# Hybrid three-branch attention with gated mixing, output projection and layer norm

A Trainium2 kernel in Tile, and a series of changes to it. Each change is traced through the code, then its result is given.

The kernel streams 512-column weight blocks from `ws` in the order of `weight_stream`, splits each into a float32r `hi` and `lo` part on ScalarE and VectorE, and forms every weight product from three float32r matmuls on TensorE. One Python loop walks the stream: each step prepares the block two steps ahead, issues its own matmuls (the last eight steps leave theirs to the closing loops), then runs the tasks registered with `at` in order of their number. Attention for the three kinds of head is spread over these tasks, with scores, transposes and values in the five-buffer `att` tag of PSUM and the streamed input projections in the three-buffer `acc` tag. Gated branches are then summed into `ys`, projected by `out_step`, added to the scaled input in `zr` and normalized by `norm`. The code runs under `tc.manual_schedule()`, while Tile assigns slots at first writes and supplies the waits between engines.

## The inputs

The reference program's inputs, by name, type and shape:

~~~text
x: float32 [1, 512, 2048]
w_in: float32 [1, 2048, 11528]
b_in: float32 [1, 11528]
swa_sinks: float32 [1, 8]
w_branch_fox: float32 [1, 512, 2048]
w_branch_swa: float32 [1, 512, 2048]
w_branch_moba: float32 [1, 512, 2048]
w_out: float32 [1, 2048, 2048]
ln_gain: float32 [1, 2048]
ln_bias: float32 [1, 2048]
~~~

## The kernel

This version passes the check below.

~~~python
from contextlib import ExitStack
import concourse.bass as bass
import concourse.tile as tile
from concourse import mybir
from concourse._compat import with_exitstack
from concourse.masks import make_identity
F32 = mybir.dt.float32
F32R = mybir.dt.float32r
AF = mybir.ActivationFunctionType
ALU = mybir.AluOpType
P = 128
S = 512
D = 2048
KD = D // P
NH = 8
HD = 64
NEG = -1.0e30
ALPHA = 2.0 ** 0.25
LN_EPS = 1e-5
FOX_Q, FOX_K, FOX_V, FOX_Z, FOX_F = 0, 512, 1024, 1536, 2048
SWA_Q, SWA_K, SWA_V, SWA_Z = 2056, 2568, 2696, 2824
MOBA_Q, MOBA_K, MOBA_V, MOBA_Z = 3336, 3848, 4360, 4872
GATES = (5384, 7432, 9480)
def tile_columns():
    cols = []
    for p in range(4):
        cols += [FOX_Q + P * p, FOX_K + P * p, FOX_Z + P * p]
    cols.append(SWA_K)
    for p in range(4):
        cols += [SWA_Q + P * p, SWA_Z + P * p]
    for p in range(4):
        cols += [MOBA_Q + P * p, MOBA_K + P * p, MOBA_Z + P * p]
    for dt in range(KD):
        cols += [g + P * dt for g in GATES]
    return cols
WARM = 10
V_CHUNKS = (
    ((FOX_V, 320), (FOX_F, 4)),
    ((FOX_V + 320, 192), (SWA_V, 128), (FOX_F + 4, 4)),
)
NV = 324
def weight_stream():
    ids = []
    t = 0
    def proj(n):
        nonlocal t
        for _ in range(n):
            ids.extend(("h", t, c) for c in range(4))
            t += 1
    proj(12)
    proj(1)
    for p in range(4):
        proj(2)
        if p % 2 == 1:
            ids.extend(("v", p // 2, g) for g in range(8))
    proj(12)
    proj(3)
    for dt in range(KD):
        if dt + 1 < KD:
            proj(3)
        ids.extend(("b", dt, b) for b in range(3))
    ids.extend(("o", ec, k) for ec in range(4) for k in range(KD))
    return ids
@with_exitstack
def hybrid_kernel(ctx: ExitStack, tc: tile.TileContext, a: dict, out: bass.AP):
    nc = tc.nc
    ctx.enter_context(nc.allow_low_precision("float32 operands split exactly into float32r parts"))
    PS = bass.MemoryType.PSUM
    psum = ctx.enter_context(tc.tile_pool(name="psum", bufs=1, space=PS))
    keep = ctx.enter_context(tc.tile_pool(name="keep", bufs=1))
    stage = ctx.enter_context(tc.tile_pool(name="stage", bufs=3))
    ozy = ctx.enter_context(tc.tile_pool(name="ozy", bufs=12))
    att_ctx = ExitStack()
    const = att_ctx.enter_context(tc.tile_pool(name="const", bufs=1))
    work = att_ctx.enter_context(tc.tile_pool(name="work", bufs=2))
    ctx.enter_context(tc.manual_schedule())
    def acc_tile(name):
        return psum.tile([P, S], F32, tag="acc", name=name, bufs=3)
    def att_tile(name):
        return psum.tile([P, S], F32, tag="att", name=name, bufs=5)
    def split(raw, hi, lo):
        nc.scalar.activation(hi, raw, AF.Copy)
        nc.vector.tensor_sub(lo, raw, hi.bitcast(F32))
    ids = weight_stream()
    raws, parts = {}, {}
    held = {}
    tasks = {}
    def at(i, order, f, *args):
        tasks.setdefault(i, []).append((order, len(tasks.get(i, ())), f, args))
    def load(j):
        if 2 * j < len(ids) and j not in raws:
            raws[j] = stage.tile([P, 1024], F32, tag="raw", name="raw")
            nc.sync.dma_start(raws[j], a["ws"][j])
    def prepare(i):
        if i >= len(ids) or i in parts:
            return None
        load(i // 2)
        raw = raws[i // 2][:, (i % 2) * S:(i % 2 + 1) * S]
        if i in held:
            hi, lo = held[i]
        else:
            hi = stage.tile([P, S], F32R, tag="hi", name="hi")
            lo = stage.tile([P, S], F32R, tag="lo", name="lo")
        parts[i] = (hi, lo)
        nc.scalar.activation(hi, raw, AF.Copy)
        def lower():
            nc.vector.tensor_sub(lo, raw, hi.bitcast(F32))
            load(i // 2 + 1)
            load(i // 2 + 2)
        return lower
    xh = keep.tile([P, KD, S], F32R, tag="bigh", name="xh")
    xl = keep.tile([P, KD, S], F32R, tag="bigl", name="xl")
    bT = keep.tile([P, 81], F32, name="bT")
    sinkc = const.tile([P, NH], F32, name="sinkc")
    nsink = const.tile([P, NH], F32, name="nsink")
    vfox = const.tile([P, 4, NH, P], F32R, tag="v", name="vfox")
    vswa = const.tile([P, 4, 2, P], F32R, name="vswa")
    flog = const.tile([P, 4, NH], F32, name="flog")
    xraw, vraw, vparts = {}, {}, {}
    def load_x(k):
        xraw[k] = ozy.tile([P, S], F32, tag="ozy", name="xraw")
        nc.sync.dma_start(xraw[k], a["xT"][k])
    def load_v(n):
        vraw[n] = stage.tile([P, 1024], F32, tag="raw", name="rawv")
        if n == 0:
            nc.sync.dma_start(vraw[n][:, :NV], a["wv"][n][:, :NV])
            load_x(0)
            nc.sync.dma_start(vraw[n][:, NV:2 * NV], a["wv"][n][:, NV:])
        else:
            nc.sync.dma_start(vraw[n][:, :2 * NV], a["wv"][n])
    def prepare_v(n):
        hi = stage.tile([P, S], F32R, tag="hi", name="hi")
        lo = stage.tile([P, S], F32R, tag="lo", name="lo")
        split(vraw[n // 2][:, (n % 2) * NV:(n % 2 + 1) * NV], hi[:, :NV], lo[:, :NV])
        if n == 0:
            for c in (slice(0, 256), slice(256, S)):
                nc.vector.tensor_copy(xh[:, 0, c], xraw[0][:, c])
                nc.vector.tensor_sub(xl[:, 0, c], xraw[0][:, c], xh[:, 0, c].bitcast(F32))
        elif n < KD:
            split(xraw[n], xh[:, n], xl[:, n])
        vparts[n] = (hi, lo)
    load_v(0)
    for k in range(1, 4):
        load_x(k)
    load_v(1)
    warm = stage.tile([P, S], F32R, tag="hi", name="warm")
    nc.vector.memset(warm.bitcast(F32), 0.0)
    wacc = att_tile("warm")
    for n in range(WARM):
        nc.tensor.matmul(wacc, warm[:, :P], warm, start=True, stop=True)
    ident = const.tile([P, P], F32, name="ident")
    make_identity(nc, ident)
    tri = work.tile([P, S], F32, tag="L", name="tri", bufs=3)
    nc.gpsimd.memset(tri, 8.0)
    nc.gpsimd.affine_select(tri, tri, pattern=[[1, S]], compare_op=ALU.is_ge, fill=0.0, base=0,
                            channel_multiplier=-1)
    causal = const.tile([P, P], F32, name="causal")
    nc.gpsimd.memset(causal, 0.0)
    nc.gpsimd.affine_select(causal, causal, pattern=[[-1, P]], compare_op=ALU.is_ge, fill=8 * NEG, base=0,
                            channel_multiplier=1)
    band = const.tile([P, 256], F32, name="band")
    nc.gpsimd.iota(band, pattern=[[1, 256]], base=-P, channel_multiplier=-1,
                   allow_small_or_imprecise_dtypes=True)
    nc.gpsimd.affine_select(band, band, pattern=[[-1, 256]], compare_op=ALU.is_ge, fill=NEG, base=P,
                            channel_multiplier=1)
    nc.gpsimd.affine_select(band, band, pattern=[[1, 256]], compare_op=ALU.is_ge, fill=NEG, base=-1,
                            channel_multiplier=-1)
    nc.gpsimd.dma_start(bT, a["bT"])
    nc.gpsimd.dma_start(sinkc, a["sinks"].to_broadcast([P, NH]))
    vb = [work.tile([P, NV], F32, tag="vb", name="vb0", bufs=1),
          work.tile([P, S], F32, tag="T", name="vb1")[:, :NV]]
    for j in range(2):
        nc.gpsimd.dma_start(vb[j], a["bv"][j:j + 1].to_broadcast([P, NV]))
    vacc = [[acc_tile(f"va{i}") for i in range(3)] + [att_tile("va3")], None]
    def v_evac(ps, st, dests):
        raw = work.tile([P, S], F32, tag="tmp", name="vraw", bufs=3)
        nc.vector.tensor_add(raw[:, :NV], vacc[ps][st][:, :NV], vb[ps])
        for dst, h0, nh, c0 in dests:
            if dst is flog:
                nc.gpsimd.tensor_copy(flog[:, st, h0:h0 + nh], raw[:, c0:c0 + nh])
                continue
            r = raw[:, c0:c0 + HD * nh].rearrange("p (h d) -> p h d", d=HD)
            nc.scalar.activation(dst[:, st, h0:h0 + nh, :HD], r, AF.Copy)
            nc.vector.tensor_sub(dst[:, st, h0:h0 + nh, HD:], r,
                                 dst[:, st, h0:h0 + nh, :HD].bitcast(F32))
    def forget_bias():
        nlf = const.tile([P, 32], F32, name="nlf")
        fl = flog.rearrange("p a b -> p (a b)")
        t0 = const.tile([P, 32], F32, name="t0")
        t1 = const.tile([P, 32], F32, name="t1")
        t2 = const.tile([P, 32], F32, name="t2")
        nc.vector.scalar_tensor_tensor(t0, fl, -1.0, fl, op0=ALU.mult, op1=ALU.max)
        nc.scalar.activation(t0, t0, AF.Exp, scale=-1.0)
        nc.vector.tensor_scalar(t1, t0, 2.0, None, op0=ALU.add)
        nc.vector.reciprocal(t1, t1)
        nc.vector.tensor_mul(t0, t0, t1)
        nc.vector.tensor_mul(t1, t0, t0)
        nc.vector.tensor_scalar(t2, t1, 2.0 / 15.0, 2.0 / 13.0, op0=ALU.mult, op1=ALU.add)
        for c in (11, 9, 7, 5, 3, 1):
            nc.vector.tensor_mul(t2, t2, t1)
            nc.vector.tensor_scalar(t2, t2, 2.0 / c, None, op0=ALU.add)
        nc.vector.tensor_mul(t2, t2, t0)
        nc.vector.tensor_scalar(t1, fl, 0.0, None, op0=ALU.min)
        nc.vector.tensor_sub(nlf, t2, t1)
        return nlf
    def running_sum(nlf):
        csum = att_tile("csum")
        for st in range(4):
            nc.tensor.matmul(csum[:NH, st * P:], nlf[:, st * NH:(st + 1) * NH], tri[:, :S - st * P],
                             start=(st == 0), stop=(st == 3))
        rows = work.tile([P, S], F32, tag="tmp", name="rows", bufs=3)
        nc.vector.tensor_copy(rows[:NH], csum[:NH])
        nc.sync.dma_start(a["scratch"], rows[:NH])
    def v_step(n):
        ps, k = divmod(n, KD)
        wh, wl = (v[:, :NV] for v in vparts.pop(n))
        for st in range(4):
            o = vacc[ps][st][:, :NV]
            lx = slice(st * P, (st + 1) * P)
            nc.tensor.matmul(o, xh[:, k, lx], wh, start=(k == 0), stop=False)
            nc.tensor.matmul(o, xl[:, k, lx], wh, start=False, stop=False)
            nc.tensor.matmul(o, xh[:, k, lx], wl, start=False, stop=(k == KD - 1))
    fox_dests = ([(vfox, 0, 5, 0), (flog, 0, 4, 320)],
                 [(vfox, 5, 3, 0), (vswa, 0, 2, 192), (flog, 4, 4, 320)])
    for n in range(2):
        prepare_v(n)
    for n in range(2 * KD):
        if n + 4 < KD:
            load_x(n + 4)
        if n % 2 == 0 and n // 2 + 2 < KD:
            load_v(n // 2 + 2)
        if n + 2 < 2 * KD:
            prepare_v(n + 2)
        else:
            prepare(n + 2 - 2 * KD)()
        if n == KD:
            vacc[1] = [att_tile(f"vc{i}") for i in range(4)]
        v_step(n)
        if n == 4:
            nc.vector.tensor_scalar(nsink, sinkc, -1.0, None, op0=ALU.mult)
        if KD + 1 <= n < KD + 5:
            v_evac(0, n - KD - 1, fox_dests[0])
    halves = (slice(0, HD), slice(HD, P))
    def q_upper(acc, t, res):
        for e in range(2):
            qs = work.tile([P, S], F32R, tag="qs", name="qs", bufs=3)
            nc.scalar.activation(qs[halves[e]], acc[halves[e]], AF.Identity, bias=bT[halves[e], t:t + 1])
            res.append(qs)
    def q_lower(acc, t, res):
        for e, qs in enumerate(res):
            mine, other = halves[e], halves[1 - e]
            nc.vector.scalar_tensor_tensor(qs[other], acc[mine], bT[mine, t:t + 1], qs[mine].bitcast(F32),
                                           op0=ALU.add, op1=ALU.subtract)
    def k_upper(acc, t, res):
        for e in range(2):
            kh = work.tile([P, S], F32R, tag="kh", name="kh", bufs=3)
            for o in halves:
                nc.scalar.activation(kh[o], acc[halves[e]], AF.Identity, bias=bT[halves[e], t:t + 1])
            res.append((kh, work.tile([P, S], F32R, tag="kl", name="kl", bufs=3)))
    def k_lower(acc, t, res):
        for e, (kh, kl) in enumerate(res):
            mine = halves[e]
            for o in halves:
                nc.vector.scalar_tensor_tensor(kl[o], acc[mine], bT[mine, t:t + 1], kh[mine].bitcast(F32),
                                               op0=ALU.add, op1=ALU.subtract)
    def z_gate(acc, t, res):
        sg = keep.tile([P, S], F32, tag="sig", name="sg", bufs=3)
        nc.scalar.activation(sg, acc, AF.Sigmoid, bias=bT[:, t:t + 1])
        res.append(sg)
    def z_silu(acc, t, res):
        ot = ozy.tile([P, S], F32, tag="ozy", name="ot")
        nc.vector.scalar_tensor_tensor(ot, acc, bT[:, t:t + 1], res[0], op0=ALU.add, op1=ALU.mult)
        res[0] = ot
    def table_for(kind, h, env):
        if kind == "fox":
            row = env["table"] = work.tile([P, S], F32, tag="row", name="row")
            nc.sync.dma_start(row, a["scratch"][h:h + 1].to_broadcast([P, S]))
            return
        w = 256 if kind == "swa" else S
        env["table"] = work.tile([P, S], F32, tag="T", name="table")
        nc.gpsimd.tensor_scalar(env["table"][:, :w], band if kind == "swa" else dist_env["dist"],
                                2.0 ** (-(h + 1)), 8.0, op0=ALU.mult, op1=ALU.mult)
    def unit_scores(kind, h, i, env, u):
        if i == 0:
            env["pth"] = work.tile([P, 13, P], F32R, tag="pth", name="pth")
            env["ptl"] = work.tile([P, 13, P], F32R, tag="ptl", name="ptl")
        u["k0"] = max(i - 1, 0) if kind == "swa" else 0
        u["n"] = (i + 1 - u["k0"]) * P
        ks = slice(u["k0"] * P, (i + 1) * P)
        qs, (kh, kl) = env["q"][env["e"]], env["k"][env["g"]]
        qi = qs[:, i * P:(i + 1) * P]
        s = u["s"] = att_tile("s")[:, :u["n"]]
        nc.tensor.matmul(s, qi, kh[:, ks], start=True, stop=False)
        nc.tensor.matmul(s, qi, kl[:, ks], start=False, stop=True)
    def unit_max(kind, h, i, env, u):
        n = u["n"]
        w = 256 if kind == "swa" else S
        full = work.tile([P, S], F32, tag="L", name="lt", bufs=3)
        lt = u["lt"] = full[:, :n]
        st = work.tile([P, 4], F32, tag="st", name="st", bufs=4)
        init = nsink[:, h:h + 1] if kind == "swa" else 3.0e38
        if kind == "fox":
            if i == 0:
                env["edge"] = work.tile([P, 4, P], F32, tag="T", name="edge")
                nc.vector.tensor_add(env["edge"], env["table"].rearrange("p (b c) -> p b c", c=P),
                                     causal[:, None, :].to_broadcast([P, 4, P]))
            else:
                nc.vector.tensor_tensor_reduce(lt[:, :n - P], u["s"][:, :n - P], env["table"][:, :n - P], -0.125,
                                               init, ALU.add, ALU.min, st[:, 2:3])
                init = st[:, 2:3]
            nc.vector.tensor_tensor_reduce(lt[:, n - P:], u["s"][:, n - P:], env["edge"][:, i], -0.125, init,
                                           ALU.add, ALU.min, st[:, 0:1])
        else:
            nc.vector.tensor_tensor_reduce(lt, u["s"], env["table"][:, w - n:w], -0.125, init, ALU.add, ALU.min,
                                           st[:, 0:1])
        if kind == "swa":
            nc.gpsimd.tensor_copy(full[:, n:n + 1], nsink[:, h:h + 1])
        u["full"], u["st"] = full, st
    def unit_exp(kind, h, i, env, u):
        full, st = u["full"], u["st"]
        m = u["n"] + 1 if kind == "swa" else u["n"]
        nc.scalar.activation(full[:, :m], full[:, :m], AF.Exp, bias=st[:, 0:1], scale=-1.0,
                             accum_out=st[:, 1:2])
    def unit_norm(kind, h, i, env, u):
        lt, st = u["lt"], u["st"]
        nc.vector.reciprocal(st[:, 3:4], st[:, 1:2])
        nc.gpsimd.tensor_scalar(lt, lt, st[:, 3:4], 1.0, op0=ALU.mult, op1=ALU.mult)
    def unit_turn(kind, h, i, env, u):
        pt = u["pt"] = att_tile("pt").rearrange("p (b c) -> p b c", c=P)
        for b in range(u["n"] // P):
            nc.tensor.transpose(pt[:, b], u["lt"][:, b * P:(b + 1) * P], ident)
    def cells(kind, i, u):
        nb = u["n"] // P
        return slice(i + u["k0"], i + u["k0"] + nb) if kind == "swa" else slice(i, i + 3 * nb - 2, 3)
    def unit_upper(kind, h, i, env, u):
        nc.scalar.activation(env["pth"][:, cells(kind, i, u)], u["pt"][:, :u["n"] // P], AF.Copy)
    def unit_lower(kind, h, i, env, u):
        c = cells(kind, i, u)
        nc.vector.tensor_sub(env["ptl"][:, c], u["pt"][:, :u["n"] // P], env["pth"][:, c].bitcast(F32))
    def head_values(kind, h, env):
        o = env["o"] = att_tile("o")
        for kb in range(4):
            q1 = min(kb + 2, 4) if kind == "swa" else 4
            cell = 2 * kb if kind == "swa" else 4 * kb
            for m, pp in enumerate((env["pth"], env["ptl"])):
                nc.tensor.matmul(o[:, kb * P:q1 * P], env["v"][:, kb, env["vh"]], pp[:, cell:cell + q1 - kb],
                                 start=(kb == 0 and m == 0), stop=(kb == 3 and m == 1), skip_group_check=True)
    def head_low(kind, h, env):
        mine = halves[env["e"]]
        env["t"] = work.tile([P, S], F32, tag="tmp", name="otmp", bufs=3)
        nc.scalar.activation(env["t"][mine], env["o"][HD:], AF.Copy)
    def head_out(kind, h, env):
        mine, o, ot, t = halves[env["e"]], env["o"], env["z"][0], env["t"]
        nc.vector.tensor_add(t[mine], o[:HD], t[mine])
        nc.gpsimd.tensor_tensor(out=ot[mine], in0=t[mine], in1=ot[mine], op=ALU.mult)
    oz = []
    def plan_pair(kind, p, base, spacing, q, k, z, v):
        oz.append(z)
        for e in range(2):
            h = 2 * p + e
            g = p // 2 if kind == "swa" else e
            env = {"q": q, "k": k, "z": z, "v": v, "vh": g if kind == "swa" else h, "e": e, "g": g}
            first = base + int(4 * e * spacing)
            at(first - (4 if kind == "fox" else 0), 0, table_for, kind, h, env)
            for i in range(4):
                s = base + int((4 * e + i) * spacing)
                u = {}
                a_ = (kind, h, i, env, u)
                at(s, 8, unit_scores, *a_)
                at(s + 1, 0, unit_max, *a_)
                at(s + 1, 5, unit_exp, *a_)
                at(s + 2, 1, unit_norm, *a_)
                at(s + 3, 8, unit_turn, *a_)
                at(s + 4, 1, unit_upper, *a_)
                at(s + 4, 6, unit_lower, *a_)
            at(s + 6, 8, head_values, kind, h, env)
            at(s + 7, 2, head_low, kind, h, env)
            at(s + 7, 7, head_out, kind, h, env)
        return s + 7
    where = {}
    for i, (kind, t, c) in enumerate(ids):
        where.setdefault((kind, t), i)
    accs, ends = {}, {}
    def proj_step(i):
        _, t, c = ids[i]
        if c == 0:
            accs[t] = acc_tile(f"h{t}")
        hi, lo = parts.pop(i)
        for j in range(4):
            k, cc = 4 * c + j, slice(j * P, (j + 1) * P)
            nc.tensor.matmul(accs[t], hi[:, cc], xh[:, k], start=(k == 0), stop=False)
            nc.tensor.matmul(accs[t], hi[:, cc], xl[:, k], start=False, stop=False)
            nc.tensor.matmul(accs[t], lo[:, cc], xh[:, k], start=False, stop=(k == KD - 1))
        if c == 3:
            for d, order, f, res in ends[t]:
                at(i + d, order, f, accs[t], t, res)
    mv_acc = {}
    def mv_step(i):
        _, hf, g = ids[i]
        if g == 0:
            mv_acc[hf] = [acc_tile(f"mv{hf}{j}") for j in range(2)]
            b = work.tile([P, NV], F32, tag="vb", name="vbm", bufs=1)[:, :256]
            nc.gpsimd.dma_start(b, a["bm"][hf:hf + 1].to_broadcast([P, 256]))
            mv_acc["b", hf] = b
        hi, lo = parts.pop(i)
        for j in range(2):
            k, cc = 2 * g + j, slice(j * 256, (j + 1) * 256)
            for st in range(4):
                o = mv_acc[hf][st // 2][:, (st % 2) * 256:(st % 2 + 1) * 256]
                lx = slice(st * P, (st + 1) * P)
                nc.tensor.matmul(o, xh[:, k, lx], hi[:, cc], start=(k == 0 and st % 2 == 0), stop=False,
                                 skip_group_check=True)
                nc.tensor.matmul(o, xl[:, k, lx], hi[:, cc], start=False, stop=False, skip_group_check=True)
                nc.tensor.matmul(o, xh[:, k, lx], lo[:, cc], start=False, stop=(k == KD - 1),
                                 skip_group_check=True)
        if g == 7:
            for st in range(4):
                at(i + 1 + st // 2, 3, mv_evac, hf, st)
    vm = {}
    def mv_evac(hf, st):
        if hf == 0 and st == 0:
            vm["v"] = const.tile([P, 4, NH, P], F32R, tag="v", name="vmoba")
        raw = work.tile([P, S], F32, tag="tmp", name="mraw", bufs=3)
        nc.vector.tensor_add(raw[:, :256], mv_acc[hf][st // 2][:, (st % 2) * 256:(st % 2 + 1) * 256],
                             mv_acc["b", hf])
        r = raw[:, :256].rearrange("p (h d) -> p h d", d=HD)
        d = vm["v"][:, st, 4 * hf:4 * hf + 4]
        nc.scalar.activation(d[:, :, :HD], r, AF.Copy)
        nc.vector.tensor_sub(d[:, :, HD:], r, d[:, :, :HD].bitcast(F32))
    def evac(t, res, *steps):
        ends[t] = [(*x, res) for x in steps]
    Q = ((1, 2, q_upper), (2, 2, q_lower))
    K = ((1, 2, k_upper), (2, 2, k_lower))
    Z = ((1, 3, z_gate), (2, 3, z_silu))
    t = 0
    last_att = 0
    for p in range(4):
        q, k, z = [], [], []
        evac(t, q, *Q)
        evac(t + 1, k, *K)
        evac(t + 2, z, *Z)
        plan_pair("fox", p, where["h", t + 1] + 3 + 4, 1.5, q, k, z, vfox)
        t += 3
    kv = []
    evac(t, kv, *K)
    t += 1
    for p in range(4):
        q, z = [], []
        evac(t, q, *Q)
        evac(t + 1, z, *Z)
        plan_pair("swa", p, where["h", t] + 3 + 4, 1.0 if p % 2 == 0 else 1.5, q, kv, z, vswa)
        t += 2
    class Lazy:
        def __getitem__(self, ix):
            return vm["v"][ix]
    dist_env = {}
    def make_dist():
        dist = work.tile([P, S], F32, tag="row", name="dist")
        nc.gpsimd.iota(dist, pattern=[[1, S]], base=-384, channel_multiplier=-1,
                       allow_small_or_imprecise_dtypes=True)
        nc.gpsimd.affine_select(dist, dist, pattern=[[-1, S]], compare_op=ALU.is_ge, fill=NEG, base=384,
                                channel_multiplier=1)
        dist_env["dist"] = dist
    at(where["h", t], 0, make_dist)
    for p in range(4):
        q, k, z = [], [], []
        evac(t, q, *Q)
        evac(t + 1, k, *K)
        evac(t + 2, z, *Z)
        last_att = plan_pair("moba", p, where["h", t + 1] + 3 + 4, 1.5 if p < 3 else 1.25, q, k, z, Lazy())
        t += 3
    gate0 = t
    mix_ctx = ExitStack()
    box = {}
    sigs, ys = {}, {}
    def open_mix():
        att_ctx.close()
        mix = box["mix"] = mix_ctx.enter_context(tc.tile_pool(name="mix", bufs=1))
        box["ozh"] = mix.tile([P, 12, S], F32R, name="ozh")
        box["ozl"] = mix.tile([P, 12, S], F32R, name="ozl")
    def split_oz(j):
        split(oz[j][0], box["ozh"][:, j], box["ozl"][:, j])
    def gate_evac(acc, t, res):
        dt = (t - gate0) // 3
        if dt % 2 == 0:
            sg = keep.tile([P, S], F32, tag="sig", name="sig", bufs=3)
        else:
            sg = box["mix"].tile([P, S], F32, tag="sig", name="sig", bufs=3)
        nc.scalar.activation(sg, acc, AF.Sigmoid, bias=bT[:, t:t + 1])
        sigs[t - gate0] = sg
    for g in range(48):
        evac(gate0 + g, None, (1, 3, gate_evac))
    def branch_step(i):
        _, dt, b = ids[i]
        br = att_tile("br")
        hi, lo = parts.pop(i)
        oh, ol = box["ozh"], box["ozl"]
        for kt in range(4):
            cc = slice(kt * P, (kt + 1) * P)
            mm = [(hi, oh), (hi, ol), (lo, oh)]
            for n, (w, o) in enumerate(mm):
                nc.tensor.matmul(br, w[:, cc], o[:, 4 * b + kt], start=(kt == 0 and n == 0),
                                 stop=(kt == 3 and n == 2))
        at(i + 1, 3, branch_evac, dt, b, br)
    def branch_evac(dt, b, br):
        if b == 0:
            if dt < 12:
                ys[dt] = ozy.tile([P, S], F32, tag="ozy", name="y")
            else:
                ys[dt] = box["mix"].tile([P, S], F32, tag="y", name="y", bufs=4)
        y, sg = ys[dt], sigs[3 * dt + b]
        if b == 0:
            nc.vector.tensor_mul(y, br, sg)
        else:
            nc.vector.tensor_mul(sg, br, sg)
            nc.vector.tensor_add(y, y, sg)
    yb = {}
    def split_y(dt):
        if dt == 0:
            yb["h"] = keep.tile([P, KD, S], F32R, tag="bigh", name="yh")
            yb["l"] = keep.tile([P, KD, S], F32R, tag="bigl", name="yl")
        split(ys[dt], yb["h"][:, dt], yb["l"][:, dt])
    zr, stats = [], []
    def open_last():
        mix_ctx.close()
        last = box["last"] = ctx.enter_context(tc.tile_pool(name="last", bufs=1))
        for st in range(4):
            zr.append(last.tile([P, D], F32, name=f"z{st}"))
            nc.gpsimd.dma_start(zr[st], a["xn"][st])
            stats.append(last.tile([P, 5 if st == 3 else 4, 6], F32, name=f"stats{st}"))
        for n in ("ln_gain", "ln_bias"):
            box[n] = last.tile([P, D], F32, name=n)
            nc.gpsimd.dma_start(box[n], a[n].to_broadcast([P, D]))
        box["eps"] = last.tile([P, 1], F32, name="epst")
        nc.vector.memset(box["eps"], LN_EPS)
        for n in range(8):
            held[where["o", 3] + 8 + n] = tuple(last.tile([P, S], F32R, name=f"w{x}{n}") for x in "hl")
    oacc = {}
    def out_mm(st, k, hi, lo, half=None):
        sl = slice(st * P, (st + 1) * P)
        o = oacc[st]
        if half is not None:
            cs = slice(half * 256, (half + 1) * 256)
            o, hi, lo = oacc[3 + half][:, :256], hi[:, cs], lo[:, cs]
        nc.tensor.matmul(o, yb["h"][:, k, sl], hi, start=(k == 0), stop=False)
        nc.tensor.matmul(o, yb["l"][:, k, sl], hi, start=False, stop=False)
        nc.tensor.matmul(o, yb["h"][:, k, sl], lo, start=False, stop=(k == KD - 1))
    def residual(ec, st, acc):
        z = zr[st][:, ec * S:(ec + 1) * S]
        nc.vector.scalar_tensor_tensor(z, z, ALPHA, acc, op0=ALU.mult, op1=ALU.add)
        nc.vector.bn_stats(stats[st][:, ec], z)
    def out_step(i):
        _, ec, k = ids[i]
        if k == 0:
            for st in range(4):
                oacc[st] = acc_tile(f"o{ec}{st}") if ec % 2 == 0 and st < 3 else att_tile(f"o{ec}{st}")
            if ec == 3:
                oacc[4] = acc_tile("o34")
        if ec == 3 and k >= 8:
            return
        hi, lo = parts.pop(i)
        for st in range(3 if ec == 3 else 4):
            out_mm(st, k, hi, lo)
        if ec == 3:
            out_mm(3, k, hi, lo, 0)
            out_mm(3, k, hi, lo, 1)
        if k == KD - 1:
            for st in range(4):
                at(i + 1, 1, residual, ec, st, oacc[st])
    def norm(st):
        mv = box["last"].tile([P, 5], F32, tag="mv", name="mv", bufs=2)
        nc.vector.bn_aggr(mv[:, 0:2], stats[st].rearrange("p a b -> p (a b)"))
        nc.scalar.activation(mv[:, 2:3], mv[:, 1:2], AF.Sqrt, bias=box["eps"])
        nc.vector.reciprocal(mv[:, 3:4], mv[:, 2:3])
        nc.vector.scalar_tensor_tensor(mv[:, 4:5], mv[:, 0:1], -1.0, mv[:, 3:4], op0=ALU.mult, op1=ALU.mult)
        for c in ((2, 0, 3, 1) if st < 3 else (2, 0, 1, 3)):
            cs = slice(c * S, (c + 1) * S)
            z, g, b = zr[st][:, cs], box["ln_gain"][:, cs], box["ln_bias"][:, cs]
            if c < 2 or (c, st) == (3, 3):
                nc.vector.scalar_tensor_tensor(z, z, mv[:, 0:1], g, op0=ALU.subtract, op1=ALU.mult)
                nc.vector.scalar_tensor_tensor(z, z, mv[:, 3:4], b, op0=ALU.mult, op1=ALU.add)
            else:
                nc.scalar.activation(z, z, AF.Identity, bias=mv[:, 4:5], scale=mv[:, 3:4])
                nc.gpsimd.tensor_tensor(out=z, in0=z, in1=g, op=ALU.mult)
                nc.gpsimd.tensor_tensor(out=z, in0=z, in1=b, op=ALU.add)
            nc.sync.dma_start(out[st * P:(st + 1) * P, cs], z)
    for st in range(4):
        at(st, 3, v_evac, 1, st, fox_dests[1])
    nl = {}
    at(4, 4, lambda: nl.update(n=forget_bias()))
    at(6, 8, lambda: running_sum(nl["n"]))
    mix0 = last_att + 1
    at(mix0, 0, open_mix)
    for j in range(12):
        at(mix0 + j // 3, 4, split_oz, j)
    b0 = where["b", 0]
    assert mix0 + 4 <= b0 + 2 and mix0 <= where["h", gate0 + 3] + 4, (mix0, b0)
    o0 = where["o", 0]
    for j in range(12):
        at(where["b", 14] + 1 + j // 2, 4, split_y, j)
    for j in range(12, 16):
        at(o0 + 1 + (j - 12), 4, split_y, j)
    at(o0 + 5, 4, open_last)
    step = {"h": proj_step, "v": mv_step, "b": branch_step, "o": out_step}
    for i in range(len(ids)):
        assert i in parts
        lower = prepare(i + 2)
        if lower:
            at(i, 2, lower)
        step[ids[i][0]](i)
        for _, _, f, args in sorted(tasks.pop(i, ()), key=lambda x: x[:2]):
            f(*args)
    first = where["o", 3] + 8
    for st in range(3):
        for n in range(8):
            out_mm(st, 8 + n, *parts[first + n])
        residual(3, st, oacc[st])
        norm(st)
    for c in range(2):
        for n in range(8):
            out_mm(3, 8 + n, *parts[first + n], c)
        z = zr[3][:, 3 * S + c * 256:3 * S + (c + 1) * 256]
        nc.vector.scalar_tensor_tensor(z, z, ALPHA, oacc[3 + c][:, :256], op0=ALU.mult, op1=ALU.add)
        nc.vector.bn_stats(stats[3][:, 3 + c], z)
    norm(3)
    assert not tasks, tasks
def kernel(x, w_in, b_in, swa_sinks, w_branch_fox, w_branch_swa, w_branch_moba, w_out, ln_gain, ln_bias):
    import numpy as np
    import concourse.bacc as bacc
    from concourse.bass_utils import run_bass_kernel_spmd
    x, w, b = np.asarray(x)[0], np.asarray(w_in)[0], np.asarray(b_in)[0]
    cols = tile_columns()
    arrays = {}
    def put(name, v):
        arrays[name] = np.ascontiguousarray(v)
    put("xT", x.T.reshape(KD, P, S))
    put("xn", x.reshape(4, P, D))
    wb = np.stack([np.asarray(v)[0] for v in (w_branch_fox, w_branch_swa, w_branch_moba)])
    wo = np.asarray(w_out)[0]
    def block(kind, t, c):
        if kind == "h":
            v = w[c * S:(c + 1) * S, cols[t]:cols[t] + P].reshape(4, P, P)
        elif kind == "v":
            n = MOBA_V + 256 * t
            v = w[c * 256:(c + 1) * 256, n:n + 256].reshape(2, P, 256)
        elif kind == "b":
            v = wb[c, :, t * P:(t + 1) * P].reshape(4, P, P)
        else:
            v = wo[c * P:(c + 1) * P, t * S:(t + 1) * S].reshape(1, P, S)
        return v.transpose(1, 0, 2).reshape(P, S)
    ids = weight_stream()
    put("ws", np.stack([np.concatenate([block(*i), block(*j)], axis=1) for i, j in zip(ids[::2], ids[1::2])]))
    put("bT", np.stack([b[c:c + P] for c in cols], axis=1))
    wv = [np.concatenate([w[:, c:c + m] for c, m in segs], axis=1) for segs in V_CHUNKS]
    put("wv", np.concatenate([v.reshape(KD // 2, 2, P, NV).transpose(0, 2, 1, 3).reshape(KD // 2, P, 2 * NV)
                              for v in wv]))
    put("bv", np.stack([np.concatenate([b[c:c + m] for c, m in segs]) for segs in V_CHUNKS]))
    put("bm", b[MOBA_V:MOBA_V + 512].reshape(2, 256))
    put("sinks", np.asarray(swa_sinks))
    put("ln_gain", np.asarray(ln_gain))
    put("ln_bias", np.asarray(ln_bias))
    nc = bacc.Bacc("TRN2", target_bir_lowering=False, num_devices=1)
    aps = {n: nc.dram_tensor(f"in_{n}", v.shape, F32, kind="ExternalInput").ap() for n, v in arrays.items()}
    aps["scratch"] = nc.dram_tensor("forget_rows", (NH, S), F32, kind="Internal").ap()
    out = nc.dram_tensor("out", (S, D), F32, kind="ExternalOutput").ap()
    with tile.TileContext(nc) as tc:
        hybrid_kernel(tc, aps, out)
    r = run_bass_kernel_spmd(nc, [{f"in_{n}": v for n, v in arrays.items()}], core_ids=[0])
    return r.results[0]["out"].reshape(1, S, D)
~~~

## The check

Each version is built for the chip and then run in the instruction-level simulator with its race detector on. The run must end, and the outputs must be finite and agree with the reference within bounds. A version can fail by a data race (a PSUM bank conflict among them), a semaphore race, a deadlock, NaN or inf, wrong values, a read of memory that it has not written, or a refusal by the build. The simulator fills memory that was never written with NaN and refuses most reads of bytes that still belong to an earlier tile. Tile gives a tile its slot at its first write; tiles of one tag take their slots in the order in which the code first writes them, while other ready work may be reordered; a deadlock over slots is found when the kernel is built.

## Change 1, to the kernel above

This one passes the check and is taken as given; a later change starts from it.

~~~diff
--- before.py
+++ after.py
@@ -555,7 +555,7 @@
             for st in range(4):
                 oacc[st] = acc_tile(f"o{ec}{st}") if ec % 2 == 0 and st < 3 else att_tile(f"o{ec}{st}")
             if ec == 3:
-                oacc[4] = acc_tile("o34")
+                oacc[4] = att_tile("o34")
         if ec == 3 and k >= 8:
             return
         hi, lo = parts.pop(i)
~~~

## Change 2, to the kernel above

~~~diff
--- before.py
+++ after.py
@@ -33,7 +33,7 @@
     for dt in range(KD):
         cols += [g + P * dt for g in GATES]
     return cols
-WARM = 10
+WARM = 7
 V_CHUNKS = (
     ((FOX_V, 320), (FOX_F, 4)),
     ((FOX_V + 320, 192), (SWA_V, 128), (FOX_F + 4, 4)),
@@ -567,23 +567,44 @@
         if k == KD - 1:
             for st in range(4):
                 at(i + 1, 1, residual, ec, st, oacc[st])
-    def norm(st):
+    def norm(st, middle=None):
+        last = st == 3
+        cut = 1536 if last else 1024
         mv = box["last"].tile([P, 5], F32, tag="mv", name="mv", bufs=2)
         nc.vector.bn_aggr(mv[:, 0:2], stats[st].rearrange("p a b -> p (a b)"))
         nc.scalar.activation(mv[:, 2:3], mv[:, 1:2], AF.Sqrt, bias=box["eps"])
+        g, b, z, rows = box["ln_gain"], box["ln_bias"], zr[st], out[st * P:(st + 1) * P]
+        def first(cs):
+            nc.vector.scalar_tensor_tensor(z[:, cs], z[:, cs], mv[:, 0:1], g[:, cs], op0=ALU.subtract, op1=ALU.mult)
+        def second(cs):
+            nc.vector.scalar_tensor_tensor(z[:, cs], z[:, cs], mv[:, 3:4], b[:, cs], op0=ALU.mult, op1=ALU.add)
+        left = [slice(c, c + S) for c in range(0, cut, S)]
+        first(left[0])
         nc.vector.reciprocal(mv[:, 3:4], mv[:, 2:3])
         nc.vector.scalar_tensor_tensor(mv[:, 4:5], mv[:, 0:1], -1.0, mv[:, 3:4], op0=ALU.mult, op1=ALU.mult)
-        for c in ((2, 0, 3, 1) if st < 3 else (2, 0, 1, 3)):
-            cs = slice(c * S, (c + 1) * S)
-            z, g, b = zr[st][:, cs], box["ln_gain"][:, cs], box["ln_bias"][:, cs]
-            if c < 2 or (c, st) == (3, 3):
-                nc.vector.scalar_tensor_tensor(z, z, mv[:, 0:1], g, op0=ALU.subtract, op1=ALU.mult)
-                nc.vector.scalar_tensor_tensor(z, z, mv[:, 3:4], b, op0=ALU.mult, op1=ALU.add)
-            else:
-                nc.scalar.activation(z, z, AF.Identity, bias=mv[:, 4:5], scale=mv[:, 3:4])
-                nc.gpsimd.tensor_tensor(out=z, in0=z, in1=g, op=ALU.mult)
-                nc.gpsimd.tensor_tensor(out=z, in0=z, in1=b, op=ALU.add)
-            nc.sync.dma_start(out[st * P:(st + 1) * P, cs], z)
+        for c in range(cut, D, S):
+            cs = slice(c, c + S)
+            nc.scalar.activation(z[:, cs], z[:, cs], AF.Identity, bias=mv[:, 4:5], scale=mv[:, 3:4])
+            nc.gpsimd.tensor_tensor(out=z[:, cs], in0=z[:, cs], in1=g[:, cs], op=ALU.mult)
+            nc.gpsimd.tensor_tensor(out=z[:, cs], in0=z[:, cs], in1=b[:, cs], op=ALU.add)
+        for cs in left[1:]:
+            first(cs)
+        if middle:
+            second(left[0])
+            middle()
+            left = left[1:]
+            for cs in left:
+                second(cs)
+            nc.sync.dma_start(rows[:, :cut], z[:, :cut])
+        else:
+            for cs in left[:2]:
+                second(cs)
+            nc.sync.dma_start(rows[:, :2 * S], z[:, :2 * S])
+            for cs in left[2:]:
+                second(cs)
+        if last:
+            nc.sync.dma_start(rows[:, 2 * S:cut], z[:, 2 * S:cut])
+        nc.sync.dma_start(rows[:, cut:], z[:, cut:])
     for st in range(4):
         at(st, 3, v_evac, 1, st, fox_dests[1])
     nl = {}
@@ -611,17 +632,20 @@
         for _, _, f, args in sorted(tasks.pop(i, ()), key=lambda x: x[:2]):
             f(*args)
     first = where["o", 3] + 8
+    def residual_half(c):
+        z = zr[3][:, 3 * S + c * 256:3 * S + (c + 1) * 256]
+        nc.vector.scalar_tensor_tensor(z, z, ALPHA, oacc[3 + c][:, :256], op0=ALU.mult, op1=ALU.add)
+        nc.vector.bn_stats(stats[3][:, 3 + c], z)
     for st in range(3):
         for n in range(8):
             out_mm(st, 8 + n, *parts[first + n])
+        if st == 2:
+            for c in range(2):
+                for n in range(8):
+                    out_mm(3, 8 + n, *parts[first + n], c)
         residual(3, st, oacc[st])
-        norm(st)
-    for c in range(2):
-        for n in range(8):
-            out_mm(3, 8 + n, *parts[first + n], c)
-        z = zr[3][:, 3 * S + c * 256:3 * S + (c + 1) * 256]
-        nc.vector.scalar_tensor_tensor(z, z, ALPHA, oacc[3 + c][:, :256], op0=ALU.mult, op1=ALU.add)
-        nc.vector.bn_stats(stats[3][:, 3 + c], z)
+        norm(st, (lambda: residual_half(0)) if st == 2 else None)
+    residual_half(1)
     norm(3)
     assert not tasks, tasks
 def kernel(x, w_in, b_in, swa_sinks, w_branch_fox, w_branch_swa, w_branch_moba, w_out, ln_gain, ln_bias):
~~~

The change cuts `WARM` to 7, rewrites `norm` with regrouped steps and stores, and moves the last row tile's matmuls and first half residual earlier. Two things are to be checked: whether both `residual_half` calls write `stats[3]` and `zr[3]` before `norm(3)` reads them, and whether every column of `zr[st]` is normalized exactly once before its store for each `cut` and `middle`.

`norm(2, ...)` receives the lambda, and its `if middle:` branch runs `second(left[0])` and then `middle()`. That call is `residual_half(0)`, which updates `zr[3][:, 1536:1792]` and writes `stats[3][:, 3]`. `residual_half(1)` follows the loop and covers columns 1792 to 2047 and record 4. Records 0 to 2 come from the residuals of `ec` 0 to 2. The matmuls for `k` 8 to 15 into `oacc[3]` and `oacc[4]` are written before both calls and use weights already in `parts`. All five records therefore exist when `norm(3)` runs `bn_aggr`.

For `st` 0 to 2, `cut` is 1024: `left` is two slices, and the ScalarE and GpSimd loop takes 1024 and 1536. Each slice of `left` passes once through `first` and once through `second`, with or without `middle`, before the store of `[:, :1024]`; `rows[:, cut:]` stores the rest. For `st == 3`, `cut` is 1536: `left` has three slices, stored as `[:, :1024]` and `[:, 1024:1536]`, and the loop handles 1536 alone. Every column is normalized once and stored once.

Verdict: it passes the check.

Result: the version passed the check.

## Change 3, to the kernel above

~~~diff
--- before.py
+++ after.py
@@ -566,7 +566,7 @@
             out_mm(3, k, hi, lo, 1)
         if k == KD - 1:
             for st in range(4):
-                at(i + 1, 1, residual, ec, st, oacc[st])
+                at(i + 1 + st // 2, 3, residual, ec, st, oacc[st])
     def norm(st):
         mv = box["last"].tile([P, 5], F32, tag="mv", name="mv", bufs=2)
         nc.vector.bn_aggr(mv[:, 0:2], stats[st].rearrange("p a b -> p (a b)"))
~~~

The residuals of row tiles 2 and 3 move one step later, and all four now run at order 3, after `lower`. Two things are to be checked: whether the `acc` slot for `oacc[4]` is freed by a `residual` that waits on no later matmul, and whether the `lower` calls now ahead of each `residual` wait only on matmuls that can already finish.

Let f be `where["o", 3]`. The `acc` tag has three slots, held at step f by the `ec == 2` tiles of row tiles 0 to 2, so `oacc[4]` needs the one that `residual(2, 0, ...)` releases. That residual has `st // 2 == 0` and runs at step f, order 3. Ahead of it on VectorE is the step's `lower`, for block f+2. Its `hi` and `lo` take the slots of block f-1, whose readers are the matmuls of step f-1. The residual's own input also ended at step f-1. Both finish before the first matmul into `oacc[4]`, so the slot is released.

`residual(2, 2, ...)` and `residual(2, 3, ...)` run at step f+1 behind the `lower` of block f+3. That `lower` needs the `hi` and `lo` slots of block f, read by the matmuls of step f, the ones into `oacc[4]` included. Those get their slot from `residual(2, 0, ...)`, which stands earlier on VectorE. The order is residual 0, matmuls of step f, `lower` of f+3, residuals 2 and 3, and it contains no circle.

Verdict: it passes the check.

Result: the version passed the check.

## Change 4, on top of change 1

~~~diff
--- before.py
+++ after.py
@@ -566,7 +566,7 @@
             out_mm(3, k, hi, lo, 1)
         if k == KD - 1:
             for st in range(4):
-                at(i + 1, 1, residual, ec, st, oacc[st])
+                at(i + 1 + st // 2, 3, residual, ec, st, oacc[st])
     def norm(st):
         mv = box["last"].tile([P, 5], F32, tag="mv", name="mv", bufs=2)
         nc.vector.bn_aggr(mv[:, 0:2], stats[st].rearrange("p a b -> p (a b)"))
~~~

The residuals of row tiles 2 and 3 move one step later, and all four run after `lower`, while `oacc[4]` uses the `att` tag. Two things are to be checked: whether `residual(2, 3, ...)` can free the slot for `oacc[4]` without waiting on a matmul into it, and whether each `lower` queued ahead gets its `hi` slot without needing that same matmul.

Let f be `where["o", 3]`. At step f the five `att` slots are held by the `ec == 2` tile of row tile 3 and by `oacc[0]` to `oacc[3]`. The second half of `out_mm(3, ...)` writes `oacc[4]`, a sixth tile, so its first matmul waits for `residual(2, 3, ...)`. With `st // 2 == 1` that residual is registered for step f+1 at order 3. It needs no result from `oacc[4]`, but its place on VectorE is behind the order-2 `lower` of block f+3.

That `lower` reads the `hi` of block f+3. The three `hi` slots hold blocks f, f+1 and f+2, and the `hi` of block f is released only when the matmuls of step f that read it are done, those into `oacc[4]` included.

The Trainium skill, "TensorE: Matmul & The Clock Gate", makes VectorE's queue strict FIFO and matmuls start in program order. So the matmul waits for `residual(2, 3, ...)`, the residual for `lower`, `lower` for `hi`, and `hi` for that matmul. The `raw` loads behind `lower` stop as well, and nothing proceeds.

Verdict: it deadlocks.

Result: the version deadlocked.

~~~text
DeadlockException: Deadlock detected!
Tile raw_11089 (needed by I-11090, InstDMACopy from kernel.py::93) is waiting for a slot of tag 'raw' (without tag= or offset=, a tile's tag is its name) of pool 'stage' (bufs=3); all of that tag's slots are held by raw_10965, raw_10999, raw_11041.
Tile hi_11047 (needed by I-11049, InstActivation from kernel.py::105) is waiting for a slot of tag 'hi' (without tag= or offset=, a tile's tag is its name) of pool 'stage' (bufs=3); all of that tag's slots are held by hi_10983, hi_11001, hi_11017.
Tile o34_11024 (needed by I-11037, InstMatmult from kernel.py::545) is waiting for a slot of tag 'att' of pool 'psum' (bufs=5); all of that tag's slots are held by o23_10739, o30_11020, o31_11021, o32_11022, o33_11023.
[cut]
~~~

## Change 5, to the kernel above

~~~diff
--- before.py
+++ after.py
@@ -33,7 +33,7 @@
     for dt in range(KD):
         cols += [g + P * dt for g in GATES]
     return cols
-WARM = 10
+WARM = 7
 V_CHUNKS = (
     ((FOX_V, 320), (FOX_F, 4)),
     ((FOX_V + 320, 192), (SWA_V, 128), (FOX_F + 4, 4)),
@@ -150,9 +150,10 @@
         nc.tensor.matmul(wacc, warm[:, :P], warm, start=True, stop=True)
     ident = const.tile([P, P], F32, name="ident")
     make_identity(nc, ident)
-    tri = work.tile([P, S], F32, tag="L", name="tri", bufs=3)
-    nc.gpsimd.memset(tri, 8.0)
-    nc.gpsimd.affine_select(tri, tri, pattern=[[1, S]], compare_op=ALU.is_ge, fill=0.0, base=0,
+    ones = work.tile([P, S], F32, tag="L", name="ones", bufs=3)
+    nc.gpsimd.memset(ones, 8.0)
+    tri = work.tile([P, S], F32R, tag="L", name="tri", bufs=3)
+    nc.gpsimd.affine_select(tri, ones, pattern=[[1, S]], compare_op=ALU.is_ge, fill=0.0, base=0,
                             channel_multiplier=-1)
     causal = const.tile([P, P], F32, name="causal")
     nc.gpsimd.memset(causal, 0.0)
@@ -202,14 +203,19 @@
         nc.vector.tensor_mul(t2, t2, t0)
         nc.vector.tensor_scalar(t1, fl, 0.0, None, op0=ALU.min)
         nc.vector.tensor_sub(nlf, t2, t1)
-        return nlf
-    def running_sum(nlf):
+        pair = work.tile([P, 4, P], F32R, tag="L", name="pair", bufs=3)
+        nc.gpsimd.memset(pair.bitcast(F32), 0.0)
+        n3 = nlf.rearrange("p (a b) -> p a b", b=NH)
+        nc.scalar.activation(pair[:, :, :NH], n3, AF.Copy)
+        nc.vector.tensor_sub(pair[:, :, 32:32 + NH], n3, pair[:, :, :NH].bitcast(F32))
+        return pair
+    def running_sum(pair):
         csum = att_tile("csum")
         for st in range(4):
-            nc.tensor.matmul(csum[:NH, st * P:], nlf[:, st * NH:(st + 1) * NH], tri[:, :S - st * P],
-                             start=(st == 0), stop=(st == 3))
+            nc.tensor.matmul(csum[:, st * P:], pair[:, st], tri[:, :S - st * P], start=(st == 0), stop=(st == 3))
         rows = work.tile([P, S], F32, tag="tmp", name="rows", bufs=3)
-        nc.vector.tensor_copy(rows[:NH], csum[:NH])
+        nc.scalar.activation(rows[:NH], csum[32:32 + NH], AF.Copy)
+        nc.vector.tensor_add(rows[:NH], csum[:NH], rows[:NH])
         nc.sync.dma_start(a["scratch"], rows[:NH])
     def v_step(n):
         ps, k = divmod(n, KD)
@@ -567,7 +573,9 @@
         if k == KD - 1:
             for st in range(4):
                 at(i + 1, 1, residual, ec, st, oacc[st])
-    def norm(st):
+    def norm(st, middle=None):
+        last = st == 3
+        cut = 1536 if last else 1024
         mv = box["last"].tile([P, 5], F32, tag="mv", name="mv", bufs=2)
         nc.vector.bn_aggr(mv[:, 0:2], stats[st].rearrange("p a b -> p (a b)"))
         nc.scalar.activation(mv[:, 2:3], mv[:, 1:2], AF.Sqrt, bias=box["eps"])
@@ -611,17 +619,20 @@
         for _, _, f, args in sorted(tasks.pop(i, ()), key=lambda x: x[:2]):
             f(*args)
     first = where["o", 3] + 8
+    def residual_half(c):
+        z = zr[3][:, 3 * S + c * 256:3 * S + (c + 1) * 256]
+        nc.vector.scalar_tensor_tensor(z, z, ALPHA, oacc[3 + c][:, :256], op0=ALU.mult, op1=ALU.add)
+        nc.vector.bn_stats(stats[3][:, 3 + c], z)
     for st in range(3):
         for n in range(8):
             out_mm(st, 8 + n, *parts[first + n])
+        if st == 2:
+            for c in range(2):
+                for n in range(8):
+                    out_mm(3, 8 + n, *parts[first + n], c)
         residual(3, st, oacc[st])
-        norm(st)
-    for c in range(2):
-        for n in range(8):
-            out_mm(3, 8 + n, *parts[first + n], c)
-        z = zr[3][:, 3 * S + c * 256:3 * S + (c + 1) * 256]
-        nc.vector.scalar_tensor_tensor(z, z, ALPHA, oacc[3 + c][:, :256], op0=ALU.mult, op1=ALU.add)
-        nc.vector.bn_stats(stats[3][:, 3 + c], z)
+        norm(st, (lambda: residual_half(0)) if st == 2 else None)
+    residual_half(1)
     norm(3)
     assert not tasks, tasks
 def kernel(x, w_in, b_in, swa_sinks, w_branch_fox, w_branch_swa, w_branch_moba, w_out, ln_gain, ln_bias):
~~~

The running sum now uses float32r `tri` and `pair` operands, `WARM` drops to 7, `norm` gains `middle`, and the last row tile's matmuls and residual are rearranged. Two things are to be checked: whether `residual_half(0)` executes before `norm(3)` reads `stats[3]` and `zr[3]`, and whether `csum` rows 0 to 7 and 32 to 39 hold the two parts that `rows` adds.

`residual_half(0)` is reached only through the lambda handed to `norm` at `st == 2`. Inside `norm` the new statements are `last = st == 3` and `cut = 1536 if last else 1024`, followed by the earlier body, which goes from `bn_aggr` to the stores without calling `middle`. `residual_half(1)` is called directly and fills `stats[3][:, 4]`. Records 0, 1 and 2 come from the residuals of the first three column blocks. `norm(3)` then applies `bn_aggr` to `stats[3]` flattened to 5 × 6 floats, and record 3 has no writer. Its bytes lie in the pool `last`, opened where `mix_ctx.close()` ended tiles such as `ozl`, so the read meets an earlier tile's memory.

In the running sum, `pair` is zeroed and then filled in columns 0 to 7 and 32 to 39, so the matching `csum` rows hold the two parts, all written.

The last 512-column block of `zr[3]` also misses its first half residual, a wrong value on a chip. `bn_aggr` opens `norm(3)`, ahead of any use of those columns, so the unwritten record is met first.

Verdict: it reads memory that it has not written, or goes out of bounds.

Result: the version read memory that it had not written, or went out of bounds.

~~~text
RuntimeError: Attempt to read data for sbuf tensor stats3_10259 (id: 1591) accessed memory that's potentially conflicting with
  - ozl_5992 (line 486, id: 945)
~~~

## Change 6, on top of change 2

~~~diff
--- before.py
+++ after.py
@@ -150,9 +150,10 @@
         nc.tensor.matmul(wacc, warm[:, :P], warm, start=True, stop=True)
     ident = const.tile([P, P], F32, name="ident")
     make_identity(nc, ident)
-    tri = work.tile([P, S], F32, tag="L", name="tri", bufs=3)
-    nc.gpsimd.memset(tri, 8.0)
-    nc.gpsimd.affine_select(tri, tri, pattern=[[1, S]], compare_op=ALU.is_ge, fill=0.0, base=0,
+    ones = work.tile([P, S], F32, tag="L", name="ones", bufs=3)
+    nc.gpsimd.memset(ones, 8.0)
+    tri = work.tile([P, S], F32R, tag="L", name="tri", bufs=3)
+    nc.gpsimd.affine_select(tri, ones, pattern=[[1, S]], compare_op=ALU.is_ge, fill=0.0, base=0,
                             channel_multiplier=-1)
     causal = const.tile([P, P], F32, name="causal")
     nc.gpsimd.memset(causal, 0.0)
@@ -202,14 +203,19 @@
         nc.vector.tensor_mul(t2, t2, t0)
         nc.vector.tensor_scalar(t1, fl, 0.0, None, op0=ALU.min)
         nc.vector.tensor_sub(nlf, t2, t1)
-        return nlf
-    def running_sum(nlf):
+        pair = work.tile([P, 4, P], F32R, tag="L", name="pair", bufs=3)
+        nc.gpsimd.memset(pair.bitcast(F32), 0.0)
+        n3 = nlf.rearrange("p (a b) -> p a b", b=NH)
+        nc.scalar.activation(pair[:, :, :NH], n3, AF.Copy)
+        nc.vector.tensor_sub(pair[:, :, 32:32 + NH], n3, pair[:, :, :NH].bitcast(F32))
+        return pair
+    def running_sum(pair):
         csum = att_tile("csum")
         for st in range(4):
-            nc.tensor.matmul(csum[:NH, st * P:], nlf[:, st * NH:(st + 1) * NH], tri[:, :S - st * P],
-                             start=(st == 0), stop=(st == 3))
+            nc.tensor.matmul(csum[:, st * P:], pair[:, st], tri[:, :S - st * P], start=(st == 0), stop=(st == 3))
         rows = work.tile([P, S], F32, tag="tmp", name="rows", bufs=3)
-        nc.vector.tensor_copy(rows[:NH], csum[:NH])
+        nc.scalar.activation(rows[:NH], csum[32:32 + NH], AF.Copy)
+        nc.vector.tensor_add(rows[:NH], csum[:NH], rows[:NH])
         nc.sync.dma_start(a["scratch"], rows[:NH])
     def v_step(n):
         ps, k = divmod(n, KD)
~~~

The forget-gate running sum is computed from float32r tiles, with `nlf` split into two parts inside `pair` and the two partial sums added in `rows`. Two things are to be checked: whether `csum[:NH]` and `csum[32:32 + NH]` hold matching high and low sums of written data, and whether `ones`, `tri` and `pair` fit the three `L` slots without blocking the attention tiles.

`pair` is `[P, 4, P]` and is cleared whole by `nc.gpsimd.memset(pair.bitcast(F32), 0.0)`. ScalarE then writes the rounded `n3` to columns 0 to 7 of each block, and VectorE writes the remainder to columns 32 to 39. Each matmul takes `pair[:, st]` and `tri`, both float32r, and fills 128 rows of `csum`, row m from column m. The `st == 0` matmul covers all 512 columns with `start=True`, and the other three add to columns from `st * P`. Rows 0 to 7 and 32 to 39 therefore hold high and low sums over the same tokens. The final `tensor_add` reads one PSUM operand and one SBUF operand, within the limit of one PSUM tensor input stated in the Trainium skill, "PSUM — Partial Sum Buffer".

`ones`, `tri` and `pair` each need 2048 bytes per partition and fill the three `L` slots. `ones` is released after `affine_select`, and the other two after the matmuls of `running_sum` at step 6. The first `lt` belongs to `unit_max` at step 12, since `where["h", 1] + 3 + 4` is 11, so it waits on no later work.

Verdict: it passes the check.

Result: the version passed the check.

## Change 7, to the kernel above

~~~diff
--- before.py
+++ after.py
@@ -33,7 +33,7 @@
     for dt in range(KD):
         cols += [g + P * dt for g in GATES]
     return cols
-WARM = 10
+WARM = 7
 V_CHUNKS = (
     ((FOX_V, 320), (FOX_F, 4)),
     ((FOX_V + 320, 192), (SWA_V, 128), (FOX_F + 4, 4)),
@@ -150,9 +150,10 @@
         nc.tensor.matmul(wacc, warm[:, :P], warm, start=True, stop=True)
     ident = const.tile([P, P], F32, name="ident")
     make_identity(nc, ident)
-    tri = work.tile([P, S], F32, tag="L", name="tri", bufs=3)
-    nc.gpsimd.memset(tri, 8.0)
-    nc.gpsimd.affine_select(tri, tri, pattern=[[1, S]], compare_op=ALU.is_ge, fill=0.0, base=0,
+    ones = work.tile([P, S], F32, tag="L", name="ones", bufs=3)
+    nc.gpsimd.memset(ones, 8.0)
+    tri = work.tile([P, S], F32R, tag="L", name="tri", bufs=3)
+    nc.gpsimd.affine_select(tri, ones, pattern=[[1, S]], compare_op=ALU.is_ge, fill=0.0, base=0,
                             channel_multiplier=-1)
     causal = const.tile([P, P], F32, name="causal")
     nc.gpsimd.memset(causal, 0.0)
@@ -202,14 +203,19 @@
         nc.vector.tensor_mul(t2, t2, t0)
         nc.vector.tensor_scalar(t1, fl, 0.0, None, op0=ALU.min)
         nc.vector.tensor_sub(nlf, t2, t1)
-        return nlf
-    def running_sum(nlf):
+        pair = work.tile([P, 4, P], F32R, tag="L", name="pair", bufs=3)
+        nc.gpsimd.memset(pair.bitcast(F32), 0.0)
+        n3 = nlf.rearrange("p (a b) -> p a b", b=NH)
+        nc.scalar.activation(pair[:, :, :NH], n3, AF.Copy)
+        nc.vector.tensor_sub(pair[:, :, 32:32 + NH], n3, pair[:, :, :NH].bitcast(F32))
+        return pair
+    def running_sum(pair):
         csum = att_tile("csum")
         for st in range(4):
-            nc.tensor.matmul(csum[:NH, st * P:], nlf[:, st * NH:(st + 1) * NH], tri[:, :S - st * P],
-                             start=(st == 0), stop=(st == 3))
+            nc.tensor.matmul(csum[:, st * P:], pair[:, st], tri[:, :S - st * P], start=(st == 0), stop=(st == 3))
         rows = work.tile([P, S], F32, tag="tmp", name="rows", bufs=3)
-        nc.vector.tensor_copy(rows[:NH], csum[:NH])
+        nc.scalar.activation(rows[:NH], csum[32:32 + NH], AF.Copy)
+        nc.vector.tensor_add(rows[:NH], csum[:NH], rows[:NH])
         nc.sync.dma_start(a["scratch"], rows[:NH])
     def v_step(n):
         ps, k = divmod(n, KD)
@@ -567,7 +573,9 @@
         if k == KD - 1:
             for st in range(4):
                 at(i + 1, 1, residual, ec, st, oacc[st])
-    def norm(st):
+    def norm(st, middle=None):
+        last = st == 3
+        cut = 1536 if last else 1024
         mv = box["last"].tile([P, 5], F32, tag="mv", name="mv", bufs=2)
         nc.vector.bn_aggr(mv[:, 0:2], stats[st].rearrange("p a b -> p (a b)"))
         nc.scalar.activation(mv[:, 2:3], mv[:, 1:2], AF.Sqrt, bias=box["eps"])
~~~

The running sum moves to float32r operands with `nlf` split inside `pair`, `WARM` becomes 7, and `norm` gains a `middle` parameter and two local variables. Two things are to be checked: whether `pair`, `tri` and `csum` give `rows` the full sum from written elements, and whether `ones`, `tri` and `pair` receive and release the three `L` slots without a circular wait.

The `memset` writes all 512 floats per partition of `pair`. `scalar.activation` places the float32r part of `nlf` in columns 0 to 7 of each 128-column block, and `tensor_sub` places `n3` minus that part in columns 32 to 39. `tri` is written in full by `affine_select` from `ones`. Four matmuls with float32r on both sides write all 128 rows of `csum`, the first with `start=True` across 512 columns. ScalarE copies rows 32 to 39 into `rows[:NH]`, and VectorE adds rows 0 to 7, so `rows` holds the sum of both parts.

Three `L` slots exist. `ones` and `tri` are written during setup, and `pair` at step 4 takes the third, so its writes wait for no release. `affine_select` frees `ones`. The matmuls at step 6 free `tri` and `pair`; their `csum` slot is available, because `va3` was evacuated in the value loop. The first `lt` is written at step 12, after all of this in the code. In `norm`, `last` and `cut` are plain Python values and the old statements keep their order.

Verdict: it passes the check.

Result: the version passed the check.

## Change 8, on top of change 2

~~~diff
--- before.py
+++ after.py
@@ -150,9 +150,10 @@
         nc.tensor.matmul(wacc, warm[:, :P], warm, start=True, stop=True)
     ident = const.tile([P, P], F32, name="ident")
     make_identity(nc, ident)
-    tri = work.tile([P, S], F32, tag="L", name="tri", bufs=3)
-    nc.gpsimd.memset(tri, 8.0)
-    nc.gpsimd.affine_select(tri, tri, pattern=[[1, S]], compare_op=ALU.is_ge, fill=0.0, base=0,
+    ones = work.tile([P, S], F32, tag="L", name="ones", bufs=3)
+    nc.gpsimd.memset(ones, 8.0)
+    tri = work.tile([P, S], F32R, tag="L", name="tri", bufs=3)
+    nc.gpsimd.affine_select(tri, ones, pattern=[[1, S]], compare_op=ALU.is_ge, fill=0.0, base=0,
                             channel_multiplier=-1)
     causal = const.tile([P, P], F32, name="causal")
     nc.gpsimd.memset(causal, 0.0)
~~~

The triangular mask is built from a separate `ones` tile into a float32r `tri`, while `forget_bias` and `running_sum` keep their code. Two things are to be checked: whether the matmul in `running_sum` may take `nlf` and `tri` with the dtypes they now have, and whether `ones` and `tri` hold `L` slots that later `lt` tiles can obtain.

`forget_bias` still creates its result with `nlf = const.tile([P, 32], F32, name="nlf")` and returns it. The mask is now `tri = work.tile([P, S], F32R, tag="L", name="tri", bufs=3)`. At step 6 `running_sum` issues `nc.tensor.matmul(csum[:NH, st * P:], nlf[:, st * NH:(st + 1) * NH], tri[:, :S - st * P], ...)`, so the stationary operand is float32 and the moving operand float32r. In the version it starts from, both were float32. The weight, score and value matmuls pair float32r with float32r, and the transposes pair float32 `lt` with float32 `ident`. A matmul with a float32 or float32r operand must have that same type on both sides, and this instruction has one of each. It is rejected as it is built, at `st == 0`.

For the slots, `ones` and `tri` take two of three `L` buffers. `ones` has its last reader in `affine_select`, and `tri` in the step 6 matmuls, ahead of the first `lt` at step 12. That place holds, but the build stops at the matmul in `running_sum`.

Verdict: the build refuses it.

Result: the version was refused by the build.

~~~text
AssertionError: matmul: lhsT has dtype dt.float32 and rhs dt.float32r; when either input is float32 or float32r both must have the same dtype (the compiler back end fails NEFF generation with NCC_IBIR034 "Mixing of 32-bit and non-32-bit Matmult inputs not supported"); tensor_copy one operand into a tile of the other's dtype
  line 692, in kernel: hybrid_kernel(tc, aps, out)
  line 634, in hybrid_kernel: f(*args)
  line 613, in <lambda>: at(6, 8, lambda: running_sum(nl["n"]))
  line 210, in running_sum: nc.tensor.matmul(csum[:NH, st * P:], nlf[:, st * NH:(st + 1) * NH], tri[:, :S - st * P],
~~~

## Change 9, on top of change 2

~~~diff
--- before.py
+++ after.py
@@ -639,13 +639,14 @@
     for st in range(3):
         for n in range(8):
             out_mm(st, 8 + n, *parts[first + n])
-        if st == 2:
-            for c in range(2):
-                for n in range(8):
-                    out_mm(3, 8 + n, *parts[first + n], c)
         residual(3, st, oacc[st])
-        norm(st, (lambda: residual_half(0)) if st == 2 else None)
-    residual_half(1)
+        norm(st)
+    for c in range(2):
+        for n in range(8):
+            out_mm(3, 8 + n, *parts[first + n], c)
+        z = zr[3][:, 3 * S + c * 256:3 * S + (c + 1) * 256]
+        nc.vector.scalar_tensor_tensor(z, z, ALPHA, oacc[3 + c][:, :256], op0=ALU.mult, op1=ALU.add)
+        nc.vector.bn_stats(stats[3][:, 3 + c], z)
     norm(3)
     assert not tasks, tasks
 def kernel(x, w_in, b_in, swa_sinks, w_branch_fox, w_branch_swa, w_branch_moba, w_out, ln_gain, ln_bias):
~~~

The last row tile's remaining matmuls and both half residuals return to a loop after the other three row tiles, and `norm` is always called without `middle`. Two things are to be checked: whether `stats[3][:, 3]` and `stats[3][:, 4]` are both written before `norm(3)` reads them, and whether the branch without `middle` finishes and stores every column of `zr[2]`.

The closing loop runs `c` 0 and 1. Each pass issues `out_mm(3, 8 + n, *parts[first + n], c)` for `n` 0 to 7, which finishes `oacc[3 + c]` at `k` 15. It then adds that tile into 256 columns of `zr[3]` and calls `bn_stats` into `stats[3][:, 3 + c]`. Records 3 and 4 are thus written, and records 0 to 2 were written by `residual(0, 3, ...)` to `residual(2, 3, ...)`. `norm(3)` follows the loop, so `bn_aggr` reads five written records and Tile's dependency orders it after them.

For `st == 2`, `cut` is 1024 and `left` holds the slices 0 to 511 and 512 to 1023. `first` is applied to `left[0]` and, through `left[1:]`, to the other. With `middle` equal to `None` the `else` branch applies `second` to `left[:2]`, which is both slices, and stores `z[:, :2 * S]`; `left[2:]` is empty. The loop over `range(cut, D, S)` completes columns 1024 to 2047 on ScalarE and GpSimd, and `rows[:, cut:]` stores them. All 2048 columns are normalized once and stored.

Verdict: it passes the check.

Result: the version passed the check.
